# A change to a kernel

A Trainium2 kernel in raw Bass. Each change is traced through the code before it is run; then its result is given, and at the end why.

## The inputs

From the reference program:

~~~python
D_MODEL = 1024
BATCH = 1
SEQ = 256
DEPTH = 2
D_FF = 2816
NORM_EPS = 1e-6
NSA_HEADS = 8
NSA_KV_HEADS = 2
NSA_GROUP = NSA_HEADS // NSA_KV_HEADS
NSA_HEAD_DIM = 64
CMP_BLOCK = 32
CMP_STRIDE = 16
SEL_BLOCK = 64
SEL_TOPK = 16
WINDOW = 512
Q_BLOCK = 128
ROPE_THETA = 10000.0
FORCE_SCORE = 1e4
SSD_HEADS = 16
SSD_HEAD_DIM = 64
SSD_D_INNER = SSD_HEADS * SSD_HEAD_DIM
SSD_GROUPS = 2
SSD_STATE = 128
SSD_CONV = 4
SSD_CHUNK = 128
SSD_NORM_EPS = 1e-5
RWKV_HEAD_DIM = 64
RWKV_HEADS = D_MODEL // RWKV_HEAD_DIM
DECAY_LORA = 64
AAA_LORA = 64
GATE_LORA = 160
RWKV_GN_EPS = 64e-5
N_EVEN = (DEPTH + 1) // 2
N_ODD = DEPTH // 2
NSA_Q_W = NSA_HEADS * NSA_HEAD_DIM
NSA_KV_W = NSA_KV_HEADS * NSA_HEAD_DIM
SSD_XBC = SSD_D_INNER + 2 * SSD_GROUPS * SSD_STATE
IN_SPLITS = (NSA_Q_W, NSA_KV_W, NSA_KV_W, NSA_KV_W, NSA_KV_W, NSA_KV_W, NSA_KV_W,
             NSA_HEADS * 3, SSD_D_INNER, SSD_XBC, SSD_HEADS)
IN_WIDTH = sum(IN_SPLITS)
MIX_OUT_WIDTH = NSA_Q_W + SSD_D_INNER
def setup_inputs(seed=0):
    out = dict(first_inputs(seed))
    for name, value in second_inputs(seed + 1).items():
        if name != "x":
            out[name + "_2"] = value
    return out
def setup_inputs(seed=0):
    import zlib
    import numpy as np
    out = dict(_drawn_inputs(seed))
    spreads = {}
    factors = {'a_cmp_pe_k': 8.0,
     'a_cmp_pe_v': 8.0,
     'c_w1': 8.0,
     'c_w2': 8.0,
     'c_ln_b': 3.984,
     'norm_g_2': 6.185,
     'lam_q2_2': 8.0,
     'subln_g_2': 8.0,
     'final_g_2': 2.672}
    for name, (base, spread) in spreads.items():
        noise = np.random.default_rng([zlib.crc32(name.encode()), seed]).standard_normal(out[name].shape)
        drawn = base * np.exp(spread * noise) if base else spread * noise
        out[name] = __import__('jax').numpy.asarray(drawn.astype(out[name].dtype))
    for name, factor in factors.items():
        out[name] = (out[name] * factor).astype(out[name].dtype)
    return out
~~~

## The kernel

This version passes the check below. Parts that the changes do not touch are left out, as marked.

~~~python
import numpy as np
import concourse.bass as bass
from concourse import mybir
from contextlib import ExitStack
F32 = mybir.dt.float32
ALU = mybir.AluOpType
ACT = mybir.ActivationFunctionType
AX = mybir.AxisListType.X
P = 128
S = 256
T = S // P
D = 1024
KD = D // P
F = 2816
NPAIR = F // (2 * P)
META = 16
L2 = META + S
# ... lines 18 to 24 left out
SH = 16
NSLOT = 6
# ... lines 27 to 100 left out
    for layer in range(2):
# ... lines 102 to 142 left out
    for layer in range(2):
# ... lines 144 to 150 left out
def model_kernel(nc, d, out, stop=None):
    ctx = ExitStack()
    with ctx:
        def sb(name, shape):
            return ctx.enter_context(nc.sbuf_tensor(name, shape, F32))
        def sem(name):
            return ctx.enter_context(nc.semaphore(name))
        ring = sb("ring", [P, NSLOT, SLOT])
        x = sb("x", [P, T, D])
        xm = sb("xm", [META, D])
        hT = sb("hT", [P, KD, L2])
# ... lines 162 to 166 left out
        arena = sb("arena", [P, 18656])
        more = sb("more", [P, 2048])
        ps = ctx.enter_context(nc.psum_tensor("ps", [P, 8, 512], F32))
        def const(name, rows=P):
# ... lines 171 to 176 left out
        forget = small[0:8, 48:50]
# ... lines 178 to 184 left out
        slot_used = sem("slot_used")
        stage_done = sem("stage_done")
        to_dve, dve_out = sem("to_dve"), sem("dve_out")
        to_act, act_out = sem("to_act"), sem("act_out")
# ... lines 189 to 201 left out
        dve_d, dve_sync, dve_link = Turn(), Turn(), Turn()
# ... lines 203 to 212 left out
        def dlink(dve, ins):
            ins.then_inc(dve_step, 1)
            dve.wait_ge(dve_step, dve_link())
# ... lines 216 to 218 left out
        def group(o, pairs, frees=0):
            for i, (l, r) in enumerate(pairs):
                last = nc.tensor.matmul(o, l, r, start=(i == 0), stop=(i == len(pairs) - 1))
                if i == 0 and frees:
                    last.then_inc(slot_used, int(frees))
            return last
        def bank_d(n):
            return ps[:, (n - 1) % 4, :]
        def bank_a(n):
            return ps[:, 4 + (n - 1) % 4, :]
        def slot8(n, w=256):
            return ring[:, n % NSLOT, 0:KD * w].rearrange("p (k n) -> p k n", k=KD)
        def slot2(n):
            return ring[:, n % NSLOT, :].rearrange("p (c n) -> p c n", c=2)
        def take_slot(pe, n):
            pe.wait_ge(slot_in[n % NSLOT], slot_value[n])
# ... lines 235 to 248 left out
        y_done, y_sum, y_sq, y_z, y_bias_in, y_rooted = sem("y_done"), sem("y_sum"), sem("y_sq"), sem("y_z"), sem("y_bias_in"), sem("y_rooted")
        x_new, x_rooted, xn_done, h_raw, h_lo, h_hi = sem("x_new"), sem("x_rooted"), sem("xn_done"), sem("h_raw"), sem("h_lo"), sem("h_hi")
        m_new, m_rooted, xm_done, hm_raw, h_meta = sem("m_new"), sem("m_rooted"), sem("xm_done"), sem("hm_raw"), sem("h_meta")
        act_y, act_z, act_s, act_b, act_x, act_h, act_m = Turn(), Turn(), Turn(), Turn(), Turn(), Turn(), Turn()
        dve_y, dve_q, dve_s, dve_z, dve_yr, dve_xr, dve_h, dve_m = Turn(), Turn(), Turn(), Turn(), Turn(), Turn(), Turn(), Turn()
# ... lines 254 to 258 left out
        def trans_pe(pe, t, b=6):
            n = pe_h()
            pe.wait_ge(xn_done, n)
            if n > 1:
                need_h(pe, n - 1)
            for k in range(KD):
                m = nc.tensor.transpose(ps[:, b + k // 4, (k % 4) * P:(k % 4 + 1) * P], xn[:, t, k * P:(k + 1) * P], ident)
                if k % 4 == 3:
                    m.then_inc(h_raw, 1)
# ... lines 268 to 296 left out
        def meta_norm_act(act, new):
            if new:
                act.wait_ge(m_new, 1)
            alink(act, nc.scalar.activation(SQM, xm[:, :], ACT.Square, accum_out=m_ss))
            nc.scalar.activation(m_ss, m_ss, ACT.Sqrt, scale=1.0 / D, bias=eps1[0:META]).then_inc(m_rooted, 1)
# ... lines 302 to 349 left out
        def hybrid_end_act(act, col):
            nc.scalar.preload_act_table(ACT.Sqrt)
            if col is None:
# ... lines 353 to 355 left out
                act.wait_ge(x_new, act_x())
                alink(act, nc.scalar.activation(SQ[:, 512:1024], x[:, 1, 512:1024], ACT.Square, accum_out=y_ss[:, 1:2]))
# ... lines 358 to 378 stand in the diff
                    meta_out_dve(dve, col)
        def hybrid_final_dve(dve):
            def out_tile(t):
                dve.wait_ge(x_rooted, dve_xr())
                dlink(dve, nc.vector.reciprocal(x_ss[:, t:t + 1], x_ss[:, t:t + 1]))
                for h in range(2):
                    c = slice(512 * h, 512 * h + 512)
                    nc.vector.scalar_tensor_tensor(xn[:, t, c], x[:, t, c], x_ss[:, t:t + 1], gains[:, FINAL_G, c], ALU.mult, ALU.mult)\
                        .then_inc(out_ready, 1)
            dve.wait_ge(y_done, dve_y())
            nc.vector.tensor_tensor(x[:, 0, :], x[:, 0, :], ps[:, 0:2, :].rearrange("p a b -> p (a b)"), ALU.add).then_inc(x_new, 1)
            out_tile(0)
            dve.wait_ge(y_done, dve_y())
# ... lines 392 to 394 left out
            dve.wait_ge(y_done, dve_y())
            nc.vector.tensor_tensor(x[:, 1, 512:1024], x[:, 1, 512:1024], ps[:, 3, :], ALU.add).then_inc(x_new, 1)
            out_tile(1)
# ... lines 398 to 409 stand in the diff
                rows(T - 1, k)
            banks()
            for k in range(nk - lag):
                if k % 2 == 0:
                    take_slot(pe, s0 + k // 2)
# ... lines 415 to 423 stand in the diff
                            m = rows(t, k, (h,))
                        m.then_inc(y_done, 1)
                    return
                for k in range(nk - lag, nk):
                    if t == tiles[0]:
                        if k % 2 == 0:
                            take_slot(pe, s0 + k // 2)
# ... lines 431 to 434 left out
                    if t == T - 1 and k % 2 == 1 and k < nk - 1:
                        m.then_inc(slot_used, 1)
                m.then_inc(y_done, 1)
            pe.drain().then_inc(slot_used, 1)
# ... lines 439 to 461 left out
        def ffn_pe(pe, call, between):
            s0, c0 = at[("ffn", call)], NPAIR * call
# ... lines 464 to 569 left out
        def ffn_act(act, call, post_col, meta, b1=6):
# ... lines 571 to 626 left out
        def ffn_dve(dve, call, post_col, gain, meta, b1=6, early=lambda dve, part: None):
# ... lines 628 to 898 left out
            def turn_d():
                n = pe_d()
                if n > 4:
                    pe.wait_ge(dve_out, n - 4)
                return bank_d(n)
# ... lines 904 to 1213 left out
            def next_d():
                n = dve_d()
                dve.wait_ge(to_dve, n)
                return bank_d(n)
# ... lines 1218 to 1409 left out
        def flat(a):
            return a.rearrange("p k n -> p (k n)")
        wa = [wide8(2048 * i) for i in range(9)]
        w_xx, w_r, w_k, w_ep, w_a, w_rk = wa[0], wa[3], wa[4], wa[6], wa[7], wa[8]
        w_kk, w_c, w_em = grow(0), grow(2), grow(10)
        vtk, gtk = bytok(wa[5]), bytok(wa[8])
        MU = [2, 1, 4, 0, 3, 5]
        MB = [wa[1], wa[2], wa[8], wa[5], wa[1], wa[2]]
        low, sg1, sg2 = more[:, 1024:1280], gains[:, 9, 768:1024], gains[:, 9, 512:640]
# ... lines 1419 to 1423 left out
        rsel = hT[:, :, :].rearrange("p k n -> p (k n)")[:, 2048:2176]
        bsum = small[:, 128:192]
        kfix = small[:, 480:488]
        ttx = arena[:, 0:1024].rearrange("p (t h) -> p t h", t=32)
        tx = arena[:, 1024:2048].rearrange("p (s h) -> p s h", s=32)
        hflat = hT[:, :, :].rearrange("p k n -> p (k n)")[:, 0:2048]
        at64 = hflat.rearrange("p (h n) -> p h n", h=32)
        at0 = more[0:32, 1024:2048].rearrange("p (h n) -> p h n", h=32)
# ... lines 1432 to 1440 stand in the diff
        rhs_sb = [arena[:, 1536 + P * b:1536 + P * (b + 1)] for b in range(4)]
        u_sb = [gains[:, 3, 512 + P * b:512 + P * (b + 1)] for b in range(4)]
        yadd = [gains[:, 11, :], more[:, 0:1024]]
        yT = wa[4]
        bonus = small[:, 384:416].rearrange("p (t h) -> p t h", t=T)
        mid = small[:, 416:432].rearrange("p (k t) -> p k t", t=T)
        emid, eend = small[:, 432:440], small[:, 440:448]
        gnm = arena[:, 18432:18464].rearrange("p (t h) -> p t h", t=T)
        gnv = arena[:, 18464:18496].rearrange("p (t h) -> p t h", t=T)
# ... lines 1450 to 1452 left out
        mix_ready, rn_done = sem("mix_ready"), sem("rn_done")
        c_ready, e_done, ax_ready, kp_ready, krr = sem("c_ready"), sem("e_done"), sem("ax_ready"), sem("kp_ready"), sem("krr")
# ... lines 1455 to 1461 stand in the diff
            def turn_a(*name):
                n = pe_a()
                if n > 4:
                    pe.wait_ge(act_out, n - 4)
                job[name] = n
                return n
            def turn_d(*name):
                n = pe_d()
                if n > 4:
                    pe.wait_ge(dve_out, n - 4)
                job[name] = n
                return n
            def norm_product(j):
                pe.wait_ge(act_out, job["k", j])
                n = turn_d("ss", j)
                group(bank_d(n)[:, 0:S], [(const("blockones"), w_c[:, j, :])]).then_inc(to_dve, 1)
# ... lines 1478 to 1560 left out
            g1 = ring[:, S_G % NSLOT, 0:KD * 160].rearrange("p (k n) -> p k n", k=KD)
            n = turn_a("g1")
            group(bank_a(n)[:, 0:S], [(g1[:, c, 0:P], MB[5][:, c, :]) for c in range(KD)], 1)
            for c in range(KD):
                for r in range(4):
                    m = nc.tensor.matmul(bank_a(n)[32 * r:32 * r + 32, S:S + P], g1[:, c, P:160], MB[5][:, c, (r // 2) * P:(r // 2 + 1) * P],
                                         start=(c == 0), stop=(c == KD - 1), skip_group_check=True)
            m.then_inc(to_act, 1)
            pe.wait_ge(mix_ready, 8 * KD)
            for c4 in range(4):
                take_slot(pe, S_V + c4)
                n = turn_a("v", c4)
                for t in range(T):
                    m = group(bank_a(n)[:, t * 256:(t + 1) * 256],
# ... lines 1575 to 1599 stand in the diff
                    n = turn_d("bonus", 1 + t)
                    for half in range(2):
                        rows = slice(64 * t + 32 * half, 64 * t + 32 * half + 16)
                        m = nc.tensor.matmul(bank_d(n)[64 * half:64 * half + 64, 0:16], bsum[rows, :], ident[rows, rows],
                                             start=True, stop=True, skip_group_check=True)
                    m.then_inc(to_dve, 1)
            def token_rows(w, j4):
# ... lines 1607 to 1666 stand in the diff
            for q in range(2, 4):
                n = t64_turn(q)
                for i in range(8):
                    m = t64_product(n, q, i)
                m.then_inc(to_dve, 1)
# ... lines 1672 to 1675 left out
            for t in range(T):
                for j4 in range(2):
                    n = turn_a("yt", t, j4)
                    for j in range(4):
                        k = 4 * j4 + j
                        if k % 2 == 0:
                            pe.wait_ge(y_gn, 4 * t + k // 2 + 1)
                        m = nc.tensor.transpose(bank_a(n)[:, j * P:(j + 1) * P], ry[:, t, k * P:(k + 1) * P], ident)
                    m.then_inc(to_act, 1)
# ... lines 1685 to 1701 left out
        def chunk_pe(pe, t, turn_a, turn_d):
            tk = slice(t * P, (t + 1) * P)
            for i in range(KD + 3):
# ... lines 1705 to 1714 left out
                if 1 <= i <= KD:
# ... lines 1716 to 1721 left out
                    for hh in range(2):
                        m = nc.tensor.matmul(bank_a(n)[:, hh * 64:hh * 64 + 64], gA[j % 4][:, hh, 1, :],
                                             vtk[:, t, j * P + hh * 64:j * P + hh * 64 + 64], start=(t == 0), stop=True,
                                             skip_group_check=True)
# ... lines 1726 to 1750 left out
        def score_parts(bank, p2, hh):
            b = bank.rearrange("p (t i n) -> p t i n", t=T, i=2)
            hd = slice(4 * p2 + hh, 4 * p2 + hh + 3, 2)
            rows = [slice(32 * q, 32 * q + 32) for q in range(4)]
# ... lines 1755 to 1758 left out
        def rwkv_act(act):
            def next_a():
                n = act_a()
                act.wait_ge(to_act, n)
                return bank_a(n)
# ... lines 1764 to 1839 left out
            alink(act, nc.scalar.activation(emid, mid[:, :, 1], ACT.Exp, scale=-DECAY))
            nc.scalar.activation(eend, w_c[:, :, P - 1], ACT.Copy).then_inc(emid_done, 1)
            b = next_a()
# ... lines 1843 to 1862 stand in the diff
                    if 1 <= i <= KD:
                        nc.scalar.activation(rhs_sb[(i - 1) % 4], next_a()[:, 0:P], ACT.Copy).then_inc(act_out, 1)
                    if 2 <= i <= KD + 1:
# ... lines 1866 to 1878 stand in the diff
            n = act_a()
            act.wait_ge(to_act, n)
            nc.scalar.activation(yT[:, 4 * j4:4 * j4 + 4, t * P:(t + 1) * P], bank_a(n).rearrange("p (k n) -> p k n", k=4), ACT.Copy)\
                .then_inc(act_out, 1)
        def group_root(act, t, q):
            v = gnv[:, t, 4 * q:4 * q + 4]
            act.wait_ge(y_var, 4 * t + q + 1)
            alink(act, nc.scalar.activation(v, v, ACT.Ln, scale=1.0 / 64, bias=const("eps")[:, 2:3]))
            nc.scalar.activation(v, v, ACT.Exp, scale=-0.5).then_inc(y_rstd, 1)
        xx_0, mix_0 = (gains[:, i, :].rearrange("p (k n) -> p k n", k=KD) for i in (1, 2))
        def rwkv_early_dve(dve, part):
            def differ(k4):
                dlink(dve, nc.vector.tensor_tensor(xx_0[:, k4, :], hT[:, k4, META - 1:META + P - 1], hT[:, k4, META:META + P], ALU.subtract))
            def mixed(k):
                nc.vector.scalar_tensor_tensor(mix_0[:, k, :], xx_0[:, k, :], colB[:, 8 * MU[0] + k:8 * MU[0] + k + 1],
                                               hT[:, k, META:META + P], ALU.mult, ALU.add).then_inc(mix_ready, 1)
# ... lines 1895 to 1908 left out
        def rwkv_dve(dve):
            col = lambda o, k: colB[:, o + k:o + k + 1]
            def next_d():
                n = dve_d()
                dve.wait_ge(to_dve, n)
                return bank_d(n)
# ... lines 1915 to 1994 left out
            nc.vector.tensor_copy(*corner).then_inc(dve_out, 1)
            nc.vector.transpose(ttx, tinv).then_inc(solved, 1)
            nc.vector.transpose(tx, tinv.rearrange("p i c -> p c i")).then_inc(solved, 1)
            dve.wait_ge(tt_zero, 1)
            dve.wait_ge(solved, 2)
            for b, c in ((0, 0), (2, 0), (1, 32)):
                rows = slice(32 * b, 32 * b + 32)
# ... lines 2002 to 2044 stand in the diff
                        for hh in range(2):
                            b = next_d()
                            if i >= 4 or t == 1:
                                dve.wait_ge(to_act, job["y", t if i >= 4 else 0, (i - 4) % KD])
                            nc.vector.tensor_tensor(gA[i % 4][:, hh, :, :], b[:, 0:3 * P].rearrange("p (w n) -> p w n", w=3),
                                                    mask3, ALU.mult).then_inc(dve_out, 1)
# ... lines 2051 to 2069 stand in the diff
        def per_head(a):
            return a.rearrange("p (h o) -> p h o", o=1).broadcast_to([P, 4, 64])
        def group_stats(dve, t, q):
            y = by_head(ry[:, t, 256 * q:256 * q + 256])
            mean, var, sq = gnm[:, t, 4 * q:4 * q + 4], gnv[:, t, 4 * q:4 * q + 4], by_head(ysq[q])
            dve.wait_ge(act_out, job["y", t, 2 * q + 1])
            dlink(dve, nc.vector.tensor_reduce(mean, y, AX, ALU.add))
            dlink(dve, nc.vector.tensor_scalar(mean, mean, 1.0 / 64, None, ALU.mult))
            dlink(dve, nc.vector.tensor_tensor(y, y, per_head(mean), ALU.subtract))
            dlink(dve, nc.vector.tensor_tensor(sq, y, y, ALU.mult))
            nc.vector.tensor_reduce(var, sq, AX, ALU.add).then_inc(y_var, 1)
        def group_norm(dve, t, q):
# ... lines 2082 to 2091 stand in the diff
            pool.wait_ge(pool_step, 1)
            nc.gpsimd.memset(more[:, 0:1024:33], 1.0).then_inc(t_zero, 1)
            for j in range(KD):
                pool.wait_ge(kp_ready, j + 1)
                pool.wait_ge(e_done, 2 * j + 2)
                nc.gpsimd.tensor_tensor(w_k[:, j, :], w_k[:, j, :], w_em[:, j, :], ALU.mult).then_inc(krr, 1)
                pool.wait_ge(act_out, job["r", j])
                nc.gpsimd.tensor_tensor(w_r[:, j, :], w_r[:, j, :], w_c[:, j, :], ALU.mult).then_inc(krr, 1)
                pool.wait_ge(krr, 3 * j + 2)
# ... lines 2101 to 2115 stand in the diff
                    .then_inc(pool_step, 1)
                pool.wait_ge(pool_step, 3 * t + 2)
                nc.gpsimd.tensor_tensor(z, z, gains[:, LN_B, :], ALU.add).then_inc(pool_step, 1)
                pool.wait_ge(pool_step, 3 * t + 3)
# ... lines 2120 to 2128 stand in the diff
        zexp = arena[:, 12928:12928 + 2 * L2].rearrange("p (b n) -> p b n", b=2)
        hprob = arena[:, 13472:13472 + 6 * PW].rearrange("p (b c n) -> p b c n", b=3, c=2)
        hprobT = arena[0:KB, 15200:15200 + 4 * 384].rearrange("p (b c n) -> p b c n", b=2, c=2)
        rth = arena[:, 16736:16736 + 2 * L2].rearrange("p (b n) -> p b n", b=2)
        hsq = arena[:, 17280:17280 + 2 * L2].rearrange("p (b n) -> p b n", b=2)
        hrs = arena[:, 17824:17824 + 2 * L2].rearrange("p (b n) -> p b n", b=2)
        fl, fl2 = arena[0:8, 18368:18368 + L2], zraw[0:8, 0, :]
# ... lines 2136 to 2149 left out
        f_ready, f_taken, x_ready, x_taken = sem("f_ready"), sem("f_taken"), sem("x_ready"), sem("x_taken")
# ... lines 2151 to 2160 left out
        def h_units(layer):
            tiles = ([T] if layer == 0 else []) + list(range(T))
# ... lines 2163 to 2182 left out
        def hybrid_pe(pe, layer):
            s = at[("hybrid", layer)]
            units, steps, norms = h_units(layer), h_steps(layer), norm_steps(layer)
            n0, lo = pe_u.n, 0 if layer == 0 else META
# ... lines 2187 to 2193 left out
            def x_turn():
                n = pe_x()
                if n > 1:
                    pe.wait_ge(x_taken, n - 1)
# ... lines 2198 to 2200 left out
            for p in range(4):
                if p < 2:
                    take_slot(pe, s + p)
# ... lines 2204 to 2210 stand in the diff
                group(f_bank(layer, raw_n[FT[p]])[:, fc],
                      [(slot8(s + p % 2)[:, k, (p // 2) * P:(p // 2 + 1) * P], hT[:, k, fc]) for k in range(KD)]).then_inc(f_ready, 1)
            s += 2
            for p in range(4, len(FT)):
                if p % 2 == 0:
                    take_slot(pe, s)
                raw_n[FT[p]] = n = f_turn()
                fc = f_cols(layer, FT[p][0])
                group(f_bank(layer, n)[:, fc], [(slot8(s)[:, k, (p % 2) * P:(p % 2 + 1) * P], hT[:, k, fc]) for k in range(KD)],
                      frees=2 if p == 4 else 1 - p % 2).then_inc(f_ready, 1)
                if p % 2 == 1:
                    s += 1
                if p == len(FT) - 1:
                    pe.drain().then_inc(slot_used, 1)
# ... lines 2225 to 2231 stand in the diff
                    pe.wait_ge(f_taken, raw_n[kind, i])
                    v_n[kind[0], i] = x_turn()
                    for b in range(3):
                        m = nc.tensor.transpose(ps[0:KB, 7, b * P:(b + 1) * P], vraw[:, i, b * KB:(b + 1) * KB], ident)
                    m.then_inc(x_ready, 1)
# ... lines 2237 to 2291 left out
        def hybrid_act(act, layer):
            units, steps, norms = h_units(layer), h_steps(layer), norm_steps(layer)
            n0, lo = act_u.n, 0 if layer == 0 else META
            act_u.n += len(units)
            nc.scalar.preload_act_table_set(LN_EXP)
            for p in range(len(FT)):
# ... lines 2298 to 2337 left out
                if p - 1 in norms:
# ... lines 2339 to 2342 left out
                    nc.scalar.activation(rs, f_bank(layer, n)[:, lo:L2], ACT.Ln, scale=1.0 / P, bias=const("eps")[:, 0:1]).then_inc(f_taken, 1)
                    act.wait_ge(f_taken, n)
                    nc.scalar.activation(rs, rs, ACT.Exp, scale=-0.5).then_inc(rs_done, 1)
        def hybrid_dve(dve, layer):
            units, steps, norms = h_units(layer), h_steps(layer), norm_steps(layer)
            n0, lo = dve_u.n, 0 if layer == 0 else META
# ... lines 2349 to 2357 left out
            for p in range(len(FT)):
                if p == 3:
                    dve.wait_ge(lam_exp, layer + 1)
                    dlink(dve, nc.vector.tensor_scalar(nlam, lam[:, 2:3], -l_init, None, ALU.add))
# ... lines 2362 to 2368 stand in the diff
                    nc.vector.tensor_tensor_scan(fl, ones[0:8, 0:1].broadcast_to([8, L2]), fl2, 0.0, ALU.mult, ALU.subtract)\
                        .then_inc(cum_ready, 1)
# ... lines 2371 to 2563 left out
~~~

## The check

Each version is built for the chip and then run in the instruction-level simulator with its race detector on. The run must end, and the outputs must be finite and agree with the reference within bounds. A version can fail by a data race, a semaphore race, a deadlock, NaN or inf, wrong values, a read of memory that it has not written, or a refusal by the build. The simulator fills memory that was never written with NaN and refuses most reads of bytes that still belong to an earlier tile.

## Change 1, to the kernel above

~~~diff
--- before.py
+++ after.py
@@ -358,21 +358,25 @@
                 act.wait_ge(y_bias_in, act_b())
                 nc.scalar.activation(x_ss[:, 1:2], y_ss[:, 1:2], ACT.Sqrt, scale=1.0 / D, bias=y_bias[:, 0:1]).then_inc(x_rooted, 1)
                 return
-            meta_norm_act(act, True)
             for t in range(T):
                 x_norm_act(act, t)
+                if t == 0:
+                    meta_norm_act(act, True)
                 h_out_act(act, t, col)
         def hybrid_end_dve(dve, col):
             if col is None:
                 hybrid_final_dve(dve)
                 return
-            dve.wait_ge(y_done, dve_y())
-            nc.vector.tensor_tensor(xm[:, :], xm[:, :], ps[0:META, 4:6, :].rearrange("p a b -> p (a b)"), ALU.add).then_inc(m_new, 1)
             for t in range(T):
                 dve.wait_ge(y_done, dve_y())
                 nc.vector.tensor_tensor(x[:, t, :], x[:, t, :], ps[:, 2 * t:2 * t + 2, :].rearrange("p a b -> p (a b)"), ALU.add).then_inc(x_new, 1)
                 x_norm_dve(dve, t)
                 if t == 0:
+                    dve.wait_ge(y_done, dve_y())
+                    for g in range(4):
+                        c = slice(256 * g, 256 * (g + 1))
+                        m = nc.vector.tensor_tensor(xm[:, c], ps[32 * g:32 * g + META, 4, 0:256], xm[:, c], ALU.add)
+                    m.then_inc(m_new, 1)
                     meta_norm_dve(dve)
                 h_out_dve(dve, t, col)
                 if t == 0:
@@ -398,12 +402,21 @@
         def product_pe(pe, s0, nk, lag, lhs, meta=False, ready=lambda k: None, amid=lambda: None, final=False, ahead=0, banks=lambda: None):
             def rows(t, k, halves=(0, 1)):
                 n = s0 + k // 2
-                o = ps[:, 2 * t:2 * t + 2, :] if t < T else ps[0:META, 4:6, :]
+                o = ps[:, 2 * t:2 * t + 2, :]
                 for h in halves:
                     m = nc.tensor.matmul(o[:, h, :], lhs(k, t), slot2(n)[:, k % 2, h * 512:(h + 1) * 512],
                                          start=(k == 0), stop=(k == nk - 1))
                 return m
-            tiles = ([T] if meta else []) + list(range(T))
+            def meta_rows():
+                for k in range(nk):
+                    for g in range(4):
+                        m = nc.tensor.matmul(ps[32 * g:32 * g + META, 4, 0:256], lhs(k, T),
+                                             slot2(s0 + k // 2)[:, k % 2, 256 * g:256 * (g + 1)],
+                                             start=(k == 0), stop=(k == nk - 1), skip_group_check=True)
+                        if k == 2 and g == 0:
+                            m.then_inc(slot_used, 1)
+                m.then_inc(y_done, 1)
+            tiles = list(range(T))
             for k in range(ahead):
                 if k % 2 == 0:
                     take_slot(pe, s0 + k // 2)
@@ -415,9 +428,11 @@
                 ready(k)
                 for t in tiles[:-1] if k < ahead else tiles:
                     m = rows(t, k)
-                if k % 2 == 1:
+                if k % 2 == 1 and not (meta and k == 1):
                     m.then_inc(slot_used, 1)
             for t in tiles:
+                if meta and t == 1:
+                    meta_rows()
                 if final and t == T - 1:
                     for h in range(2):
                         for k in range(nk - lag, nk):
@@ -1432,9 +1447,9 @@
         m32 = more[:, 1024:2048].rearrange("p (h n) -> p h n", h=32)
         t64 = flat(w_em).rearrange("p (h n) -> p h n", h=32)
         m64 = flat(w_c).rearrange("p (h n) -> p h n", h=32)
-        tts = [flat(wa[1 + t]).rearrange("p (h n) -> p h n", h=SH) for t in range(T)]
+        tts = [flat(wa[(6, 2)[t]]).rearrange("p (h n) -> p h n", h=SH) for t in range(T)]
         ry = hflat.rearrange("p (t n) -> p t n", t=T)
-        btk, ktk = arena[:, 12288:13312], arena[:, 13312:14336]
+        btk, ktk = arena[:, 2048:3072], arena[:, 3072:4096]
         s0bd = gains[:, 10, :].rearrange("p (j n) -> p j n", j=KD)
         gA = [(arena[:, 768 * b:768 * (b + 1)] if b < 2 else gains[:, 2:4, :].rearrange("p a n -> p (a n)")[:, 768 * (b - 2):768 * (b - 1)])
               .rearrange("p (h w n) -> p h w n", h=2, w=3) for b in range(4)]
@@ -1455,7 +1470,8 @@
         kfix_in = sem("kfix_in")
         h_zero, t_zero, tt_zero, x_out = sem("h_zero"), sem("t_zero"), sem("tt_zero"), sem("x_out")
         solved, sc_dve, sc_act, pool_step = sem("solved"), sem("sc_dve"), sem("sc_act"), sem("pool_step")
-        y_var, y_rstd, y_gn, yadd_ready, emid_done, bonus_in = sem("y_var"), sem("y_rstd"), sem("y_gn"), sem("yadd_ready"), sem("emid_done"), sem("bonus_in")
+        y_var, y_rstd, y_gn, yadd_ready, emid_done, decay_in = sem("y_var"), sem("y_rstd"), sem("y_gn"), sem("yadd_ready"), sem("emid_done"), sem("decay_in")
+        y_scaled, s0_zero = sem("y_scaled"), sem("s0_zero")
         job = {}
         def rwkv_pe(pe):
             s = at["rwkv"]
@@ -1575,25 +1591,6 @@
                               [(MB[4][:, c, t * P:(t + 1) * P], slot8(S_V + c4)[:, c, :]) for c in range(KD)], 1 - t)
                 m.then_inc(to_act, 1)
             s = S_V + 4
-            pe.wait_ge(sc_dve, 1)
-            for t in range(T):
-                n = turn_d("m32", t)
-                for h in range(SH):
-                    ch = SH * t + h
-                    for g in range(2):
-                        m = nc.tensor.matmul(bank_d(n)[64 * g + 32:64 * g + 64, 32 * h:32 * h + 32],
-                                             at0[:, ch, :] if g == 0 else at64[64:96, ch, 32:64], t64[64 * g:64 * g + 32, ch, 0:32],
-                                             start=True, stop=True, skip_group_check=True)
-                m.then_inc(to_dve, 1)
-            pe.wait_ge(krr, 3 * KD)
-            n = turn_d("bonus", 0)
-            for k in range(KD):
-                for g in range(4):
-                    m = nc.tensor.matmul(bank_d(n)[32 * g:32 * g + 16, 0:64], rsel[:, 16 * k:16 * k + 16], w_rk[:, k, 64 * g:64 * g + 64],
-                                         start=(k == 0), stop=(k == KD - 1), skip_group_check=True)
-                    if k == 0 and g == 0:
-                        m.then_inc(slot_used, 1)
-            m.then_inc(to_dve, 1)
             def bonus_rows():
                 pe.wait_ge(dve_out, job["bonus", 0])
                 for t in range(T):
@@ -1607,60 +1604,88 @@
                 n = turn_a("tok", w, j4)
                 for j in range(4):
                     m = nc.tensor.transpose(bank_a(n)[:, j * P:(j + 1) * P], (w_a, w_k)[w][:, 4 * j4 + j, 0:P], ident)
+                    if (w, j4, j) == (0, 0, 0):
+                        m.then_inc(slot_used, 1)
                 m.then_inc(to_act, 1)
             def m64_turn(q):
                 pe.wait_ge(dve_out, job["t32", q // 2])
-                return turn_d("m64", q // 2, q % 2)
+                return turn_a("m64", q // 2, q % 2)
             def t64_turn(q):
-                pe.wait_ge(dve_out, job["m64", q // 2, q % 2])
+                pe.wait_ge(act_out, job["m64", q // 2, q % 2])
                 return turn_d("t64", q // 2, q % 2)
             def m64_product(n, q, i):
                 ch = 8 * q + i
-                return nc.tensor.matmul(bank_d(n)[64:P, 64 * i:64 * i + 64], at64[0:64, ch, :], t64[0:64, ch, :],
+                return nc.tensor.matmul(bank_a(n)[64:P, 64 * i:64 * i + 64], at64[0:64, ch, :], t64[0:64, ch, :],
                                         start=True, stop=True, skip_group_check=True)
             def t64_product(n, q, i):
                 ch = 8 * q + i
                 return nc.tensor.matmul(bank_d(n)[0:64, 64 * i:64 * i + 64], m64[64:P, ch, :], tts[ch // SH][64:P, ch % SH, 64:P],
                                         start=True, stop=True, skip_group_check=True)
-            take_slot(pe, s)
-            pe.wait_ge(act_out, job["g1",])
-            quads = [(t, h) for t in range(T) for h in range(2)]
-            for t, h in quads:
-                nc.tensor.matmul(bank_a(turn_a("g2", t, h)), sg1[:, t * P:(t + 1) * P], slot2(s)[:, 0, h * 512:(h + 1) * 512],
-                                 start=True, stop=False)
-            for r, (t, h) in enumerate(quads):
-                rows = slice(32 * r, 32 * r + 32)
-                nc.tensor.matmul(bank_a(job["g2", t, h]), sg2[rows, :], slot2(s)[rows, 1, h * 512:(h + 1) * 512],
-                                 start=False, stop=True).then_inc(to_act, 1)
-            pe.wait_ge(sc_dve, 2)
-            pe.wait_ge(sc_act, 1)
-            for t in range(T):
+            def m32_product(t):
+                n = turn_d("m32", t)
+                for h in range(SH):
+                    ch = SH * t + h
+                    for g in range(2):
+                        m = nc.tensor.matmul(bank_d(n)[64 * g + 32:64 * g + 64, 32 * h:32 * h + 32],
+                                             at0[:, ch, :] if g == 0 else at64[64:96, ch, 32:64], t64[64 * g:64 * g + 32, ch, 0:32],
+                                             start=True, stop=True, skip_group_check=True)
+                        if ch == 0 and g == 0:
+                            m.then_inc(slot_used, 1)
+                m.then_inc(to_dve, 1)
+            def t32_product(t):
                 pe.wait_ge(dve_out, job["m32", t])
                 n = turn_d("t32", t)
                 for h in range(SH):
                     ch = SH * t + h
                     for g in range(2):
                         lo, hi = slice(64 * g, 64 * g + 32), slice(64 * g + 32, 64 * g + 64)
-                        m = nc.tensor.matmul(bank_d(n)[lo, 32 * h:32 * h + 32], m32[hi, ch, :], tts[t][hi, h, hi],
-                                             start=True, stop=True, skip_group_check=True)
-                        if ch == 0 and g == 0:
-                            m.then_inc(slot_used, 1)
+                        nc.tensor.matmul(bank_d(n)[lo, 32 * h:32 * h + 32], m32[hi, ch, :], tts[t][hi, h, hi],
+                                         start=True, stop=True, skip_group_check=True)
                     m = nc.tensor.matmul(bank_d(n)[32:64, 32 * h:32 * h + 32], tts[t][32:64, h, 32:64], m32[32:64, ch, :],
                                          start=True, stop=True, skip_group_check=True)
                 m.then_inc(to_dve, 1)
+            def gate_first(t, h):
+                nc.tensor.matmul(bank_a(turn_a("g2", t, h)), sg1[:, t * P:(t + 1) * P], slot2(s)[:, 0, h * 512:(h + 1) * 512],
+                                 start=True, stop=False)
+            def bonus_product():
+                pe.wait_ge(krr, 3 * KD)
+                n = turn_d("bonus", 0)
+                for k in range(KD):
+                    for g in range(4):
+                        m = nc.tensor.matmul(bank_d(n)[32 * g:32 * g + 16, 0:64], rsel[:, 16 * k:16 * k + 16], w_rk[:, k, 64 * g:64 * g + 64],
+                                             start=(k == 0), stop=(k == KD - 1), skip_group_check=True)
+                m.then_inc(to_dve, 1)
+            pe.wait_ge(sc_dve, 1)
+            m32_product(0)
+            take_slot(pe, s)
+            pe.wait_ge(act_out, job["g1",])
+            gate_first(0, 0)
+            m32_product(1)
+            gate_first(0, 1)
+            gate_first(1, 0)
+            pe.wait_ge(sc_dve, 2)
+            t32_product(0)
+            gate_first(1, 1)
+            bonus_product()
+            pe.wait_ge(sc_act, 1)
+            t32_product(1)
+            for r, (t, h) in enumerate((t, h) for t in range(T) for h in range(2)):
+                rows = slice(32 * r, 32 * r + 32)
+                nc.tensor.matmul(bank_a(job["g2", t, h]), sg2[rows, :], slot2(s)[rows, 1, h * 512:(h + 1) * 512],
+                                 start=False, stop=True).then_inc(to_act, 1)
             token_rows(0, 0)
             token_rows(0, 1)
             for q in range(2):
                 n = m64_turn(q)
                 for i in range(8):
                     m = m64_product(n, q, i)
-                m.then_inc(to_dve, 1)
+                m.then_inc(to_act, 1)
             for q in range(2):
                 n_m, n_t = m64_turn(q + 2), t64_turn(q)
                 for i in range(8):
                     m = m64_product(n_m, q + 2, i)
                     if i == 7:
-                        m.then_inc(to_dve, 1)
+                        m.then_inc(to_act, 1)
                     m = t64_product(n_t, q, i)
                 m.then_inc(to_dve, 1)
                 token_rows(1, q)
@@ -1843,20 +1868,30 @@
             nc.scalar.activation(sg1, b[:, 0:S], ACT.Sigmoid)
             nc.scalar.activation(sg2, b[:, S:S + P], ACT.Sigmoid).then_inc(act_out, 1)
             for c in range(4):
+                if c == 3:
+                    act.wait_ge(solved, 1)
+                    act.wait_ge(tt_zero, 3)
+                    for b in range(4):
+                        rows = slice(32 * b, 32 * b + 32)
+                        m = nc.scalar.activation(tts[1][rows, :, rows], ttx[rows, :, SH:2 * SH].rearrange("p t h -> p h t"), ACT.Copy)
+                    m.then_inc(sc_act, 1)
                 m = nc.scalar.activation(vtk[:, :, c * 256:(c + 1) * 256], next_a().rearrange("p (t n) -> p t n", t=T), ACT.Copy)
                 m.then_inc(act_out, 1)
-            act.wait_ge(solved, 1)
-            act.wait_ge(tt_zero, 2)
-            for b in range(4):
-                rows = slice(32 * b, 32 * b + 32)
-                m = nc.scalar.activation(tts[1][rows, :, rows], ttx[rows, :, SH:2 * SH].rearrange("p t h -> p h t"), ACT.Copy)
-            m.then_inc(sc_act, 1)
             for t in range(T):
                 for h in range(2):
                     nc.scalar.activation(gtk[:, t, h * 512:(h + 1) * 512], next_a(), ACT.Copy).then_inc(act_out, 1)
-            for w in range(2):
-                for j4 in range(2):
-                    nc.scalar.activation((btk, ktk)[w][:, j4 * 512:(j4 + 1) * 512], next_a(), ACT.Copy).then_inc(act_out, 1)
+            def token_rows_out(w, j4):
+                nc.scalar.activation((btk, ktk)[w][:, j4 * 512:(j4 + 1) * 512], next_a(), ACT.Copy).then_inc(act_out, 1)
+            def m64_out(q):
+                b = next_a().rearrange("p (h n) -> p h n", h=8)
+                nc.scalar.activation(m64[64:P, 8 * q:8 * q + 8, :], b[64:P], ACT.Copy).then_inc(act_out, 1)
+            token_rows_out(0, 0)
+            token_rows_out(0, 1)
+            m64_out(0)
+            m64_out(1)
+            for q in range(2):
+                m64_out(q + 2)
+                token_rows_out(1, q)
             nc.scalar.preload_act_table_set(LN_EXP)
             for t in range(T):
                 for i in range(KD + 3):
@@ -1866,13 +1901,14 @@
                         nc.scalar.activation(u_sb[(i - 2) % 4], next_a()[:, 0:P], ACT.Copy).then_inc(act_out, 1)
                     if i >= 3:
                         nc.scalar.activation(ry[:, t, (i - 3) * P:(i - 2) * P], next_a()[:, 0:P], ACT.Copy).then_inc(act_out, 1)
-                    if t == 1 and 1 <= i <= 4:
-                        group_root(act, 0, i - 1)
-                    if t == 1 and i >= 5 and i % 2 == 1:
-                        group_root(act, 1, (i - 5) // 2)
+                    if t == 1 and i in (1, 3, 5, 7):
+                        group_root(act, 0, i // 2)
+                    if t == 1 and i == 9:
+                        group_root(act, 1, 0)
             for j4 in range(2):
                 yt_out(act, 0, j4)
-            group_root(act, 1, 3)
+            for q in range(1, 4):
+                group_root(act, 1, q)
             for j4 in range(2):
                 yt_out(act, 1, j4)
         def yt_out(act, t, j4):
@@ -2002,43 +2038,35 @@
                 m = nc.vector.tensor_copy(t64[rows, :, c:c + 32], tx[rows, :, :].rearrange("p s h -> p h s"))
                 if b == 2:
                     m.then_inc(sc_dve, 1)
-            for t in range(T):
+            dve.wait_ge(tt_zero, 2)
+            for b in range(4):
+                rows = slice(32 * b, 32 * b + 32)
+                m = nc.vector.tensor_copy(tts[0][rows, :, rows], ttx[rows, :, 0:SH].rearrange("p t h -> p h t"))
+            m.then_inc(sc_dve, 1)
+            dve.wait_ge(emid_done, 1)
+            nc.vector.tensor_tensor(emid, emid, eend, ALU.mult).then_inc(decay_in, 1)
+            def m32_out(t):
                 b = next_d().rearrange("p (h n) -> p h n", h=SH)
                 cs = slice(SH * t, SH * t + SH)
                 nc.vector.tensor_copy(m32[32:64, cs, :], b[32:64])
                 nc.vector.tensor_copy(m32[96:P, cs, :], b[96:P]).then_inc(dve_out, 1)
-            dve.wait_ge(tt_zero, 3)
-            for b in range(4):
-                rows = slice(32 * b, 32 * b + 32)
-                m = nc.vector.tensor_copy(tts[0][rows, :, rows], ttx[rows, :, 0:SH].rearrange("p t h -> p h t"))
-            m.then_inc(sc_dve, 1)
-            nc.vector.tensor_copy(bsum, next_d()[:, 0:64]).then_inc(dve_out, 1)
-            for t in range(T):
+            def t32_out(t):
                 b = next_d().rearrange("p (h n) -> p h n", h=SH)
                 cs = slice(SH * t, SH * t + SH)
                 nc.vector.tensor_copy(tts[t][0:32, :, 32:64], b[0:32])
                 nc.vector.tensor_copy(t64[32:64, cs, 0:32], b[32:64])
                 nc.vector.tensor_copy(tts[t][64:96, :, 96:P], b[64:96]).then_inc(dve_out, 1)
-            def m64_out(q):
-                b = next_d().rearrange("p (h n) -> p h n", h=8)
-                nc.vector.tensor_copy(m64[64:P, 8 * q:8 * q + 8, :], b[64:P]).then_inc(dve_out, 1)
-            def t64_out(q):
+            m32_out(0)
+            m32_out(1)
+            t32_out(0)
+            nc.vector.tensor_copy(bsum, next_d()[:, 0:64]).then_inc(dve_out, 1)
+            t32_out(1)
+            for q in range(4):
                 b = next_d().rearrange("p (h n) -> p h n", h=8)
                 nc.vector.tensor_copy(tts[q // 2][0:64, 8 * (q % 2):8 * (q % 2) + 8, 64:P], b[0:64]).then_inc(dve_out, 1)
-            m64_out(0)
-            m64_out(1)
-            for q in range(2):
-                m64_out(q + 2)
-                t64_out(q)
-            t64_out(2)
-            t64_out(3)
             for t in range(T):
                 nc.vector.tensor_copy(bonus[:, t, :], next_d()[:, 0:16]).then_inc(dve_out, 1)
-            dve.wait_ge(dve_out, dve_d.n)
-            dve.wait_ge(emid_done, 1)
-            nc.vector.tensor_tensor(emid, emid, eend, ALU.mult).then_inc(bonus_in, 1)
             mask3 = cst[:, CONST["upper"][0]:CONST["upper"][0] + 3 * P].rearrange("p (w n) -> p w n", w=3)
-            nc.vector.memset(s0bd, 0.0)
             for t in range(T):
                 for i in range(KD + 3):
                     if i < KD:
@@ -2051,19 +2079,23 @@
                     if i >= 3 and t == 0:
                         j = i - 3
                         b = next_d()
+                        dve.wait_ge(s0_zero, 1)
+                        dve.wait_ge(decay_in, 1)
                         for hh in range(2):
                             hs = slice(hh * 64, hh * 64 + 64)
                             m = nc.vector.tensor_scalar(s0bd[hs, j, hs], b[hs, hs], emid[hs, j:j + 1], None, ALU.mult)
                         m.then_inc(dve_out, 1)
-                    if t == 1 and i <= 3:
-                        group_stats(dve, 0, i)
-                    if t == 1 and 2 <= i <= 5:
-                        group_norm(dve, 0, i - 2)
-                    if t == 1 and i >= 5 and i % 2 == 1:
-                        group_stats(dve, 1, (i - 5) // 2)
-                    if t == 1 and i >= 6 and i % 2 == 0:
-                        group_norm(dve, 1, (i - 6) // 2)
+                    if t == 1 and i in (2, 4, 6, 8):
+                        group_norm(dve, 0, i // 2 - 1)
+                    if t == 1 and i in (0, 2, 4, 6):
+                        group_stats(dve, 0, i // 2)
+                    if t == 1 and i in (8, 10):
+                        group_stats(dve, 1, i // 2 - 4)
+            group_norm(dve, 1, 0)
+            group_stats(dve, 1, 2)
+            group_norm(dve, 1, 1)
             group_stats(dve, 1, 3)
+            group_norm(dve, 1, 2)
             group_norm(dve, 1, 3)
         def by_head(a):
             return a.rearrange("p (h n) -> p h n", n=64)
@@ -2082,10 +2114,7 @@
             c = slice(256 * q, 256 * q + 256)
             y = ry[:, t, c]
             dve.wait_ge(y_rstd, 4 * t + q + 1)
-            dlink(dve, nc.vector.tensor_tensor(by_head(y), by_head(y), per_head(gnv[:, t, 4 * q:4 * q + 4]), ALU.mult))
-            dve.wait_ge(yadd_ready, T)
-            dlink(dve, nc.vector.tensor_tensor(y, y, gtk[:, t, c], ALU.mult))
-            nc.vector.tensor_tensor(y, y, yadd[t][:, c], ALU.add).then_inc(y_gn, 1)
+            nc.vector.tensor_tensor(by_head(y), by_head(y), per_head(gnv[:, t, 4 * q:4 * q + 4]), ALU.mult).then_inc(y_scaled, 1)
         def rwkv_pool(pool):
             pool.wait_ge(mix_ready, KD + 1)
             nc.gpsimd.memset(more[:, 0:1024], 0.0).then_inc(pool_step, 1)
@@ -2101,15 +2130,14 @@
                 nc.gpsimd.tensor_tensor(w_rk[:, j, :], w_k[:, j, :], w_r[:, j, :], ALU.mult).then_inc(krr, 1)
             pool.wait_ge(ax_ready, KD)
             nc.gpsimd.memset(t64[0:32, :, 32:64], 0.0).then_inc(tt_zero, 1)
+            nc.gpsimd.memset(flat(wa[6]), 0.0).then_inc(tt_zero, 1)
             pool.wait_ge(to_act, job["g1",])
             nc.gpsimd.memset(flat(wa[2]), 0.0).then_inc(tt_zero, 1)
-            pool.wait_ge(to_act, job["v", 3])
-            nc.gpsimd.memset(flat(wa[1]), 0.0).then_inc(tt_zero, 1)
-            pool.wait_ge(bonus_in, 1)
+            pool.wait_ge(to_dve, job["t64", 1, 1])
+            nc.gpsimd.memset(s0bd.rearrange("p j n -> p (j n)"), 0.0).then_inc(s0_zero, 1)
+            pool.wait_ge(dve_out, job["bonus", T])
             for t in range(T):
                 pool.wait_ge(act_out, job["g2", t, 1])
-                if t == 0:
-                    pool.wait_ge(to_dve, job["t64", 1, 1])
                 z = yadd[t]
                 zh, vh = z.rearrange("p (h n) -> p h n", n=64), vtk[:, t, :].rearrange("p (h n) -> p h n", n=64)
                 nc.gpsimd.tensor_tensor(zh, vh, bonus[:, t, :].rearrange("p (h o) -> p h o", o=1).broadcast_to([P, SH, 64]), ALU.mult)\
@@ -2120,9 +2148,19 @@
                 nc.gpsimd.tensor_tensor(z, z, gtk[:, t, :], ALU.mult).then_inc(pool_step, 1)
                 pool.wait_ge(pool_step, 3 * t + 4)
                 nc.gpsimd.tensor_tensor(gtk[:, t, :], gtk[:, t, :], gains[:, LN_G, :], ALU.mult).then_inc(yadd_ready, 1)
+            pool.wait_ge(yadd_ready, T)
+            for t in range(T):
+                for q in range(4):
+                    c = slice(256 * q, 256 * q + 256)
+                    y = ry[:, t, c]
+                    pool.wait_ge(y_scaled, 4 * t + q + 1)
+                    nc.gpsimd.tensor_tensor(y, y, gtk[:, t, c], ALU.mult).then_inc(pool_step, 1)
+                    pool.wait_ge(pool_step, 3 * T + 2 + 4 * t + q)
+                    nc.gpsimd.tensor_tensor(y, y, yadd[t][:, c], ALU.add).then_inc(y_gn, 1)
         fmh = arena[:, 0:16 * L2].rearrange("p (i n) -> p i n", i=16)
         hmT = arena[:, 4352:4352 + KD * L2].rearrange("p (k n) -> p k n", k=KD)
         KB, PW = 96, 288
+        LQ = L2 // 4
         vraw = arena[:, 6528:6528 + 4 * PW].rearrange("p (b n) -> p b n", b=4)
         tokv = arena[0:KB, 7680:7680 + 3 * D].rearrange("p (b n) -> p b n", b=3)
         zraw = arena[:, 10752:10752 + KD * L2].rearrange("p (k n) -> p k n", k=KD)
@@ -2204,7 +2242,8 @@
                 raw_n[FT[p]] = n = f_turn()
                 fc = slice(f_cols(layer, FT[p][0]).start, META + P)
                 group(f_bank(layer, n)[:, fc], [(slot8(s + p % 2)[:, k, (p // 2) * P:(p // 2 + 1) * P], hT[:, k, fc]) for k in range(KD)])
-            trans_pe(pe, 1)
+                if p == 2 - layer:
+                    trans_pe(pe, 1)
             need_h(pe, pe_h.n)
             for p in range(4):
                 fc = slice(META + P, L2)
@@ -2225,7 +2264,13 @@
                 if p == 7:
                     take_slot(pe, s)
                     x_turn()
-                    group(ps[0:8, 7, 0:L2], [(slot8(s, 8)[:, k, :], hT[:, k, :]) for k in range(KD)], frees=True).then_inc(x_ready, 1)
+                    for k in range(KD):
+                        for g in range(4):
+                            m = nc.tensor.matmul(ps[32 * g:32 * g + 8, 7, 0:LQ], slot8(s, 8)[:, k, :], hT[:, k, LQ * g:LQ * (g + 1)],
+                                                 start=(k == 0), stop=(k == KD - 1), skip_group_check=True)
+                            if k == 0 and g == 0:
+                                m.then_inc(slot_used, 1)
+                    m.then_inc(x_ready, 1)
                     s += 1
                 kind, i = FT[p - 1] if p > 0 else ("", 0)
                 if kind in ("dv", "fv"):
@@ -2362,7 +2407,10 @@
                     dlink(dve, nc.vector.tensor_tensor(nlam, nlam, lam[:, 1:2], ALU.subtract))
                 if p == 7:
                     dve.wait_ge(x_ready, dve_x())
-                    nc.vector.tensor_scalar(fl, ps[0:8, 7, 0:L2], forget[:, layer:layer + 1], None, ALU.add).then_inc(x_taken, 1)
+                    for g in range(4):
+                        m = nc.vector.tensor_scalar(fl[:, LQ * g:LQ * (g + 1)], ps[32 * g:32 * g + 8, 7, 0:LQ], forget[:, layer:layer + 1],
+                                                    None, ALU.add)
+                    m.then_inc(x_taken, 1)
                 if p == 9:
                     dve.wait_ge(fl_log, layer + 1)
                     dlink(dve, nc.vector.scalar_tensor_tensor(fl2, fl, 0.0, fl2, ALU.min, ALU.subtract))
~~~

### Trace

1. Hunks in order.
- hybrid_end: meta residual moves after tile 0. It now reads four PSUM blocks at partitions 32g, bank 4, columns 0:256. `meta_norm_act` moves after `x_norm_act(act, 0)`.
- product_pe: `meta_rows` after tile 0's tail; the slot release for k==1 moves into it.
- rwkv views: `tts` moves to wa[6]/wa[2], `btk`/`ktk` to arena 2048:4096.
- rwkv_pe: m32, bonus, t32 and gate products reordered; m64 turns move from the DVE banks to the ACT banks.
- rwkv_act, rwkv_dve, rwkv_pool: matching order, new `y_scaled`, `s0_zero`, `decay_in`, and the last two group-norm operations on the pool.
- hybrid_pe/dve: `trans_pe(pe, 1)` placement; forget gate in four column blocks, LQ = 272/4 = 68.

2. Does `meta_rows` hold its slots? It reads slots s0 + k//2 for all k, after tile 0's tail has taken the last ones. Normal releases for odd k < nk-lag would free a slot before meta reads it. The diff withholds k==1 and increments at `k == 2 and g == 0`. The matmul at k=2 issues after all k=1 matmuls, and matmuls complete in order, so slot 0 is free there. But k=3 still releases slot 1 in the main loop if nk-lag > 3. With nk=8 and lag 6, only k=0,1 run in the main loop. The lag at the calls is left out. If nk = 12 (MIX_OUT_WIDTH 1536/128) and lag = 10, the six slots hold exactly all of them. The special case for k==1 alone fits that value.

3. Tail releases: `if t == T - 1 and k % 2 == 1 and k < nk - 1` fire in tile 1's loop, after meta. Last is the drain. Count: one for slot 0 in meta, the rest in the tail, so totals match and stay in order.

4. y_done order: tile 0 tail, meta, tile 1. DVE waits: t=0, meta, t=1. Three turns, the same order. The meta operands: `ps[32*g:32*g+META, 4, 0:256]` in quadrant g and `xm[:, c]` at partition 0. Two inputs start in different partitions, but one is in PSUM, so the two-SBUF-input quadrant rule does not apply. start flags: each g writes its own quadrant of bank 4, so the zero regions are disjoint. M=16 puts columns at 32g, legal.

5. Could bank 4 collide with others? Previously meta used banks 4 and 5; now only 4. `trans_pe` uses b=6 by default, banks 6 and 7. Tile 0 uses banks 0, 1. Tile 1 uses 2, 3. DVE reads bank 4 after the semaphore. Nothing new enters.

6. ACT order at t=0: `x_norm_act(0)`, `meta_norm_act` waiting m_new, `h_out_act(0)`. DVE: x_new, `x_norm_dve(0)`, then meta add, `meta_norm_dve`, `h_out_dve(0)`. PE for the meta rows depends on neither. x_norm_dve needs x_norm_act(0), which precedes m_new's wait on ACT. No cycle. Four DVE writes before m_new: only the last increments; same-engine DVE completions are in order on a FIFO engine.

7. tts: wa[6] is `w_ep`, wa[2] is MB[1] and MB[5]. Zeroing wa[6] follows `ax_ready, KD`; the last reader of w_ep is not printed, though ax is presumably built from it. wa[2] is zeroed after `to_act, job["g1",]`, as before. tt_zero order: t64 corner 1, wa[6] 2, wa[2] 3. DVE waits 2 before writing tts[0]=wa[6]; ACT waits 3 before tts[1]=wa[2]. Consistent.

8. Is there a position of wa[i] that `btk` hits? wide8(2048*i) over the arena gives wa[1] = 2048:4096, so btk/ktk lie in old wa[1] = MB[0] and MB[4]. MB[4] is read by the v products. btk is written by ACT after `next_a()` for tok, whose PE transposes follow the v matmuls in order. Safe. Old btk at 12288 was wa[6], now tts[0]; old tts[0] at wa[1] is replaced. The exchange is exact.

9. Slot releases in rwkv_pe: formerly bonus (k==0,g==0) released the last v slot and t32 (ch==0, each t) released. Old t32 increments: `ch == 0` holds only for t=0, so one. Now m32 `ch == 0 and g == 0` at t=0 releases the v slot, and token_rows (0,0,0) releases slot s. Slot s's last readers are the sg2 matmuls, before token_rows. Equal totals.

10. PE bank turns. ACT: g2 ×4, tok(0,0), tok(0,1), m64 0, m64 1, then per q: m64(q+2), tok(1,q). ACT consumer: v×4, gtk ×4, tok ×2, m64_out 0, 1, then m64_out(q+2), token_rows_out(1,q). Matches. DVE: m32 0, m32 1, t32 0, bonus 0, t32 1, t64 0..3, bonus 1, 2. DVE consumer: m32_out 0, 1, t32_out 0, bsum, t32_out 1, four t64, two bonus copies. Matches.

11. Bank accumulation: gate_first opens four groups in four ACT banks; each turn waits act_out n-4, so the v copies. ACT copies v 3 only after `solved, 1` and tt_zero 3. gate_first(1,1) needs v3's copy; ACT's wait needs DVE `transpose ttx` and the pool. DVE sc_dve 1 is before that. No PE dependency beyond g1. Pool tt_zero 3 needs g1's to_act and krr work; no cycle. DVE's `tt_zero 2`, `emid_done 1` come from ACT before g1. No cycle.

12. t32_product(0) waits sc_dve 2 (tts[0]) and dve_out m32 0. t32_product(1) waits sc_act. `m64_turn` waits t32 of q//2; m64_product reads at64 and t64. m64 lies in w_c, written by ACT rows 64:128. Is w_c still read? The pool's w_r×w_c is covered by krr 3·KD in bonus_product, ahead of m64 on PE. `eend` copied w_c on ACT earlier. t64 product waits act_out m64. Its lhs m64 and rhs tts rows 64:P were written by t32_out, covered transitively by the m64 turn.

13. t32_out writes tts[1] on DVE after ACT's copies, through sc_act → PE → to_dve. t64_out writes tts[0:64, 64:P] after the same chain. Closed.

14. s0bd = gains row 10: memset by pool after `to_dve, job["t64",1,1]`, as yadd's old wait; the diff shows the earlier wait there for yadd[0]/yadd[1] sharing (gains 11, more 0:1024 = at0/t-related). yadd writes still follow it, on the pool. PE's first s0bd reader is in chunk t=1 after dve_out of s0bd. If t=0 skips S0, fine; the corner writes wait s0_zero. DVE removed `dve_out, dve_d.n` wait: bonus is now read by the pool behind `dve_out, job["bonus", T]`, T=2, the last job. emid is read as a scalar behind `decay_in`. Closed.

15. Pool group norm. pool_step counts: 1 initially; per t three increments: 2,3,4 then 5,6,7, so 7 = 3T+1. The first norm multiply makes 8 = 3T+2+0. Wait value 3T+2+4t+q at t=0,q=0 is 8. Correct; at t=1,q=3 it is 15, matching the eighth. `yadd_ready, T` precedes. y_scaled comes 4t+q+1 in order: DVE group_norm calls run (0,0) at i=2, (0,1) 4, (0,2) 6, (0,3) 8, then (1,0..3). In order.

16. y_var/y_rstd order: stats (0,q) at i=0,2,4,6; (1,0) at 8; (1,1) at 10; then (1,2), (1,3). ACT roots: (0,0..3) at i=1,3,5,7; (1,0) at 9; (1,1..3) after yt_out(0). DVE group_norm(0,0) at i=2 waits root at ACT i=1. ACT at i=1 takes rhs 0, which needs PE and DVE's gA at i<KD, earlier. At DVE i=8, norm(0,3) waits root at ACT i=7. ACT i=7 consumes ry item 4 for t=1, from PE i=7, with DVE gA 7 issued in i=7. Fine. stats(1,0) at i=8 waits `job["y",1,1]`, ACT i=4. stats(1,1) at 10 waits y(1,3), ACT i=6.

17. Tail cycle? ACT yt_out(0) waits PE transposes, which wait y_gn 4 from the pool, which needs y_scaled 4 from DVE i=8. DVE i=8 has no dependence on the tail. Then DVE group_norm(1,0) waits root at ACT i=9, before yt_out. norm(1,1) needs root after yt_out(0), free to run. y_gn at `4*t + k//2 + 1` is 5..8. No cycle. Pool inputs are SBUF only: ry, gtk, yadd. ry, in hflat, is also touched elsewhere only in other columns. group_stats' `ysq[q]` is reused for t=1 on DVE only, as printed.

18. Forget gate: four blocks at partitions 32g, 8 rows, 68 columns, each its own quadrant of bank 7; k==0 starts clear only their quadrant. Old `frees=True` fired at the first matmul, releasing the previous slot, same here. Output `fl` at arena partition 0, PSUM input at 32g, `forget` scalar at partitions 0:8: legal on SBUF/PSUM mix. fl is later read after `x_taken`-gated ACT work; the last block increments, in DVE order.

19. `if p == 2 - layer`: the printed loop is `for p in range(4)`, so p=2 for layer 0 and p=1 for layer 1; called once. trans_pe(1) waits xn_done and `need_h(n-1)`, and writes banks 6 and 7. f_turn banks are left out, so whether f_bank overlaps 6 or 7 for p=3 is not visible. Moving it earlier adds PE blocking on xn_done(1), which DVE and ACT produce before they enter that layer's hybrid code; the PE products needed by that path are issued earlier.

20. Forecast: every printed counter and bank order agrees. The riskiest access is tts[0] over w_ep, closed on its pool side by `pool.wait_ge(ax_ready, KD)`, with meta_rows' slot retention next, resting on an unprinted lag. A pass is expected.

Verdict before the run: it passes the check (chance of passing: 77 in 100).

### Result

The version passed the check. It also gave the right result on a Trainium2 chip.

## Why change 1 passed

A near version deadlocked:

~~~text
DeadlockException: Deadlock detected!
simulate(): machine quiescent with 30 timeline(s) still parked — deadlock:
  core 0 I-12122: parked on SemWait { wait: SyncWait { sync_type: semaphore, id: 114, ant_name: Some("to_dve"), wait_mode: sem_ge_imm, wait_value: Some(28), wait_reg: None }, receive_overhead_ns: 7 }
  core 0 I-14035: parked on SemWait { wait: SyncWait { sync_type: semaphore, id: 112, ant_name: Some("slot_used"), wait_mode: sem_ge_imm, wait_value: Some(139), wait_reg: None }, receive_overhead_ns: 0 }
[cut]
~~~

From that version to this one:

~~~diff
--- before.py
+++ after.py
@@ -1680,5 +1680,5 @@
                 for i in range(8):
                     m = m64_product(n, q, i)
-                m.then_inc(to_dve, 1)
+                m.then_inc(to_act, 1)
             for q in range(2):
                 n_m, n_t = m64_turn(q + 2), t64_turn(q)
@@ -1686,5 +1686,5 @@
                     m = m64_product(n_m, q + 2, i)
                     if i == 7:
-                        m.then_inc(to_dve, 1)
+                        m.then_inc(to_act, 1)
                     m = t64_product(n_t, q, i)
                 m.then_inc(to_dve, 1)
~~~

The easiest place to break was the move of the m64 products from the DVE banks to the ACT banks. Three lines must agree: the turn `return turn_a("m64", q // 2, q % 2)`, the reader `m64_out` through `next_a()`, and the increment after the product. What keeps it right is `m.then_inc(to_act, 1)`, in both loops that issue m64 products. `next_a()` waits on `to_act` for the ACT job number, so every ACT turn owes one `to_act` increment.

The near version differs only in those two lines: it raises `to_dve`. By the code, ACT then waits at `m64_out(0)` for a `to_act` value that never comes. PE issues m64 0 and 1, passes `m64_turn(2)`, and stops in `t64_turn(0)` at `pe.wait_ge(act_out, job["m64", q // 2, q % 2])`. `to_dve` meanwhile holds two increments too many, so DVE's first two t64 waits can be met without a t64 product (not run as a separate fault). The printed `to_dve` wait for 28 is likely a later t64 wait, by DVE or the pool. The `slot_used` wait for 139 is likely a weight load waiting for a slot that the stopped PE never frees. The message names neither engine. The rule comes from the code.

The trace in hindsight. The forecast was right. Step 10 decided it by matching turn order on both engines, but it never quoted the increments; the near version has the same turn order and deadlocks. `m.then_inc(to_act, 1)` in both m64 loops was the missing check.

Step 11 has two false clauses. "`tt_zero 2`, `emid_done 1` come from ACT": `tt_zero` 2 is the pool's memset of `wa[6]`, after `ax_ready`; only `emid_done` is ACT's. "DVE sc_dve 1 is before that": it follows `nc.vector.transpose(ttx, tinv)`, behind `dve.wait_ge(solved, 2)`. Neither makes a cycle.

Three more clauses are false, without harm. Step 12 says that the lhs `m64` was written by `t32_out`; ACT's `m64_out` writes it, and the `act_out` wait in `t64_turn` covers it. Of the rhs, `t32_out` writes only `tts[t][64:96, :, 96:P]`; the diagonal blocks are the earlier copies out of `ttx`. Step 14 places `at0` in `more` 0:1024; it is `more[0:32, 1024:2048]`. Step 17 says that `ry` is touched elsewhere only in other columns; `at64` is a view of the same `hflat`, read by the earlier PE products.

Steps 2 (`lag`), 7 (last reader of `w_ep`), 14 (the s0bd reader) and 19 (`f_turn` banks) rested on left-out lines; the run settles those doubts for this build.

To carry over. When a product moves from one consumer engine's bank turns to another's, check all three together for every loop that issues it: the turn, the semaphore that the last product raises, and the wait of the reader.
